# A change to a kernel

A Trainium2 kernel in Tile. Each change is traced through the code before it is run; then its result is given, and at the end why.

## The inputs

From the reference program:

~~~python
D_MODEL = 1024
BATCH = 1
SEQ = 1024
DEPTH = 2
F32 = jnp.float32
CTX_LEN = 256
GRID_W = 64
ATTN_W = 3 * D_MODEL // 4
ATTN_HEAD_DIM = 64
ATTN_HEADS = ATTN_W // (2 * ATTN_HEAD_DIM)
ATTN_QK_W = ATTN_HEADS * 2 * ATTN_HEAD_DIM
ATTN_V_W = ATTN_HEADS * 2 * ATTN_HEAD_DIM
F_W = D_MODEL - ATTN_W
F_GROUP_W = 64
F_GROUPS = F_W // F_GROUP_W
ATTN_IN_W = 2 * ATTN_QK_W + ATTN_V_W + F_W
Q_BLOCK = 128
ROPE_BASE = 10000.0
SSD_W = 3 * D_MODEL // 4
SSD_HEAD_DIM = 64
SSD_HEADS = SSD_W // SSD_HEAD_DIM
SSD_GROUPS = 2
SSD_STATE = 128
SSD_CHUNK = 128
XBC_W = SSD_W + 2 * SSD_GROUPS * SSD_STATE
DT_W = 2 * SSD_HEADS
S5_W = D_MODEL - SSD_W
S5_GROUP_W = 16
S5_GROUPS = S5_W // S5_GROUP_W
S5_STATE = 64
SSM_TAIL_W = XBC_W + DT_W + S5_W
SSM_IN_W = SSD_W + SSM_TAIL_W
CONV_K = 3
D_FF = 2816
ALPHA = (2 * DEPTH) ** 0.25
BETA = (8 * DEPTH) ** -0.25
N_EVEN = (DEPTH + 1) // 2
N_ODD = DEPTH // 2
LN_EPS = 1e-5
kernel_name = 'hybrid_diffattn_fnet_s5_ssd_block'
~~~

The reference program's inputs, by name, type and shape:

~~~text
x: float32 [1, 1024, 1024]
c: float32 [1, 1024]
ctx: float32 [1, 256, 1024]
c_ctx: float32 [1024]
ada_w: float32 [2, 1024, 6144]
ada_b: float32 [2, 6144]
ln_g: float32 [2, 2, 1024]
ln_b: float32 [2, 2, 1024]
ffn_w_up: float32 [2, 1024, 5632]
ffn_b_up: float32 [2, 5632]
ffn_conv_w: float32 [2, 3, 5632]
ffn_conv_b: float32 [2, 5632]
ffn_w_down: float32 [2, 2816, 1024]
ffn_b_down: float32 [2, 1024]
attn_w_in: float32 [1, 1024, 2560]
attn_lambda: float32 [1, 4, 64]
attn_subln_g: float32 [1, 128]
fourier_w: float32 [1, 4, 64, 64]
fourier_b: float32 [1, 256]
attn_w_out: float32 [1, 1024, 1024]
ssm_w_in: float32 [1, 1024, 2328]
ssd_conv_w: float32 [1, 3, 1280]
ssd_conv_b: float32 [1, 1280]
ssd_a_log: float32 [1, 2, 12]
ssd_dt_bias: float32 [1, 2, 12]
ssd_d: float32 [1, 12]
ssd_norm_g: float32 [1, 768]
s5_lambda_re: float32 [1, 2, 16, 64]
s5_lambda_im: float32 [1, 2, 16, 64]
s5_log_dt: float32 [1, 2, 16]
s5_b_re: float32 [1, 16, 64, 16]
s5_b_im: float32 [1, 16, 64, 16]
s5_c_re: float32 [1, 2, 16, 16, 64]
s5_c_im: float32 [1, 2, 16, 16, 64]
s5_d: float32 [1, 256]
s5_glu_w: float32 [1, 256, 256]
s5_glu_b: float32 [1, 256]
ssm_w_out: float32 [1, 1024, 1024]
~~~

## The kernel

This version passes the check below. Parts that the changes do not touch are left out, as marked.

~~~python
import math
from contextlib import ExitStack
import numpy as np
import concourse.bass as bass
import concourse.tile as tile
from concourse import mybir
from concourse.masks import make_identity
F32 = mybir.dt.float32
F32R = mybir.dt.float32r
AF = mybir.ActivationFunctionType
ALU = mybir.AluOpType
PSUM = bass.MemoryType.PSUM
DRAM = bass.MemoryType.DRAM
P = 128
D = 1024
KB = D // P
NLAT, NCTX = 1024, 256
NTOK = NLAT + NCTX
NTT = NTOK // P
# ... lines 20 to 23 left out
EPS_H = EPS / (ALPHA * ALPHA)
HEADS = 6
AW = 768
DFF = 2816
NFB = DFF // P
# ... lines 29 to 38 left out
    cs, sn = np.cos(ang).T, np.sin(ang).T
# ... lines 40 to 66 left out
def body(nc, tc, a, out):
    es = ExitStack()
    gp = es.enter_context(tc.tile_pool(name="gp", bufs=1))
    dp = es.enter_context(tc.tile_pool(name="dp", bufs=1, space=DRAM))
    V, S, G, T = nc.vector, nc.scalar, nc.gpsimd, nc.tensor
    dma = nc.sync.dma_start
    ident = gp.tile([P, P], F32, name="ident")
    make_identity(nc, ident)
    def fr(t):
        return t.bitcast(F32)
    def split(hi, lo, src, eng=None):
        S.activation(hi, src, AF.Copy)
        (eng or V).tensor_tensor(out=lo, in0=src, in1=fr(hi), op=ALU.subtract)
    def rsqrt(pool, out_, v, scale, eps, n, tag, V=V):
# ... lines 81 to 104 left out
        def __init__(self, eng):
            self.eng, self.q = eng, []
        def __getattr__(self, name):
            return lambda *a_, **k_: self.q.append((name, a_, k_))
        def run(self, n):
            while self.q:
                for _ in range(min(n, len(self.q))):
                    name, a_, k_ = self.q.pop(0)
                    getattr(self.eng, name)(*a_, **k_)
                yield
    class Rec:
        def __init__(self):
            self.q, self.live = [], False
# ... lines 118 to 127 left out
        def run(self, n):
            while self.q:
                for f, a_, k_ in self.q[:n]:
                    f(*a_, **k_)
                del self.q[:n]
                yield
            self.live = True
    def vexp(pool, out_, x, n, tag, V=V):
# ... lines 136 to 143 left out
        V.scalar_tensor_tensor(out=x, in0=k, scalar=-0.693359375, in1=x, op0=ALU.mult, op1=ALU.add)
        V.scalar_tensor_tensor(out=x, in0=k, scalar=2.12194440e-4, in1=x, op0=ALU.mult, op1=ALU.add)
# ... lines 146 to 149 left out
        V.tensor_tensor(out=y, in0=y, in1=x, op=ALU.mult)
        V.scalar_tensor_tensor(out=y, in0=y, scalar=1.0, in1=x, op0=ALU.add, op1=ALU.mult)
        V.tensor_scalar(q, k, 0.5, MAGIC, ALU.mult, ALU.add)
        V.tensor_scalar(q, q, MAGIC, None, ALU.subtract)
        V.tensor_tensor(out=k, in0=k, in1=q, op=ALU.subtract)
        V.tensor_scalar(q.bitcast(I32), q, 127.0, 8388608.0, ALU.add, ALU.mult)
        V.tensor_scalar(k.bitcast(I32), k, 127.0, 8388608.0, ALU.add, ALU.mult)
        V.scalar_tensor_tensor(out=y, in0=y, scalar=1.0, in1=q, op0=ALU.add, op1=ALU.mult)
        V.tensor_tensor(out=out_, in0=y, in1=k, op=ALU.mult)
    def vln(pool, out_, x, n, tag, V=V):
# ... lines 160 to 168 left out
        V.scalar_tensor_tensor(out=t, in0=x, scalar=-c, in1=t, op0=ALU.add, op1=ALU.mult)
        V.tensor_tensor(out=x, in0=t, in1=t, op=ALU.mult)
# ... lines 171 to 174 left out
        V.tensor_tensor(out=out_, in0=out_, in1=t, op=ALU.mult)
        V.scalar_tensor_tensor(out=out_, in0=out_, scalar=math.log(c), in1=q, op0=ALU.add, op1=ALU.add)
    psb = es.enter_context(tc.tile_pool(name="psb", bufs=1, space=PSUM))
    pst = es.enter_context(ExitStack())
    pp = pst.enter_context(tc.tile_pool(name="ps0", bufs=1, space=PSUM))
    def side_bank():
        return psb.tile([P, 512], F32, name="bg", bufs=2)
    def cols_from_rows(pool, bank, src_list, dst):
        pos, cur, cnt, groups = 0, [], 0, []
        for s_ in src_list:
# ... lines 185 to 213 left out
    mods_d = [dp.tile([2, 6 * D], F32, name=f"modsd{l}") for l in range(2)]
    def ada_silu(pool):
        st = pool.tile([2 * KB, P], F32, name="sst")
        dma(out=st[0:KB, :], in_=a['c_ctx'].rearrange("(n p) -> n p", p=P))
        dma(out=st[KB:2 * KB, :], in_=a['c'].rearrange("b (n p) -> (b n) p", p=P))
        s2 = pool.tile([2 * KB, P], F32, name="sst2")
        S.activation(s2, st, AF.Silu)
        pt = pp.tile([P, 512], F32, name="tr", bufs=2)
# ... lines 222 to 226 left out
    def ada_steps(pool, bank, l, chunks, dl, gap, one=False):
        src = a['ada_w'][l].rearrange("(k p) n -> p k n", p=P)
        ks = [0, None, None, 4] if one else [0, 4]
# ... lines 230 to 233 left out
        def load(i):
            c, k0 = steps[i]
            w[i] = pool.tile([P, 4, 512], F32, name="adaw", bufs=1 if one else dl)
            dma(out=w[i], in_=src[:, k0:k0 + 4, c * 512:(c + 1) * 512])
        def product(i):
            c, k0 = steps[i]
            if k0 == 0:
                pr[c] = bank()
                dma(out=bb[0:2, :], in_=a['ada_b'][l:l + 1, c * 512:(c + 1) * 512].broadcast_to([2, 512]))
            ada_product(pr[c], w.pop(i), k0)
        def add(c):
            rw[c] = pool.tile([P, 512], F32, name="adar")
            V.tensor_tensor(out=rw[c], in0=pr.pop(c), in1=bb, op=ALU.add)
# ... lines 247 to 284 left out
        V.tensor_tensor(out=bi, in0=sc, in1=b.unsqueeze(2).broadcast_to([P, KB, 2]), op=ALU.mult)
        V.tensor_tensor(out=bi, in0=bi, in1=modc[l][:, 8 * i:8 * (i + 1), :], op=ALU.add)
        V.tensor_tensor(out=sc, in0=sc, in1=g.unsqueeze(2).broadcast_to([P, KB, 2]), op=ALU.mult)
        return sc, bi
    def bc_row(pool, ap1, name, **kw):
        t = pool.tile([P, ap1.shape[1]], F32, name=name, **kw)
        dma(out=t, in_=ap1.broadcast_to([P, ap1.shape[1]]))
        return t
    def turned(psp, zt, q, nb=2):
        pt = psp.tile([P, 512], F32, name="tr", bufs=nb)
# ... lines 295 to 298 left out
    def emit_u(upool, psp, uh, ul, zt, tt, sc, bi, coff=0, defer=False, nb=2, by_tile=False, halves=(0, 1), there=None):
        st = 0 if tt < 2 else 1
# ... lines 301 to 319 left out
    def wload(pool, src, c0, n, tag, bufs_f=1, bufs_s=2):
        kb = src.shape[0] // P
        wf = pool.tile([P, kb, n], F32, name=tag + "f", bufs=bufs_f)
        dma(out=wf, in_=src.rearrange("(k p) n -> p k n", p=P)[:, :, c0:c0 + n])
        wh = pool.tile([P, kb, n], F32R, name=tag + "h", bufs=bufs_s)
        wl = pool.tile([P, kb, n], F32R, name=tag + "l", bufs=bufs_s)
        split(wh, wl, wf)
        return wh, wl
    def proj_fm(psp, wh, wl, c0, uh, ul, chunks, tag="mm", bufs=6):
        pts = [psp.tile([P, 512], F32, name=tag, bufs=bufs) for _ in chunks]
# ... lines 330 to 343 left out
    z_d = dp.tile([NTOK, D], F32, name="zd")
# ... lines 345 to 354 left out
        dma(out=d64, in_=a['k_dft64'].rearrange("w p n -> p w n"))
# ... lines 356 to 382 left out
        for _ in range(7):
            yield
        cw = fp.tile([P, 2, 2, P], F32, name="cw")
        pt = bank()
        for w_ in range(2):
# ... lines 388 to 393 left out
        for s_, (off, N, kd, ka) in enumerate(seqs):
# ... lines 395 to 467 left out
    def cmul(o, x, y, tmp, tmp2, V=V, G=G):
        V.tensor_tensor(out=tmp, in0=x[1], in1=y[1], op=ALU.mult)
        V.tensor_tensor(out=o[0], in0=x[0], in1=y[0], op=ALU.mult)
        V.tensor_tensor(out=o[0], in0=o[0], in1=tmp, op=ALU.subtract)
        G.tensor_tensor(out=tmp2, in0=x[1], in1=y[0], op=ALU.mult)
        G.tensor_tensor(out=o[1], in0=x[0], in1=y[1], op=ALU.mult)
        G.tensor_tensor(out=o[1], in0=o[1], in1=tmp2, op=ALU.add)
    def s5_tables(qp, tag):
        rec = Rec()
        V, S, G, T = [rec.of(e) for e in (nc.vector, nc.scalar, nc.gpsimd, nc.tensor)]
        lam_ = []
        for nm in ('s5_lambda_re', 's5_lambda_im'):
# ... lines 480 to 494 left out
        V.tensor_tensor(out=dl, in0=dtc, in1=lr, op=ALU.mult)
# ... lines 496 to 501 left out
        V.tensor_tensor(out=ph[:, 0], in0=dtc, in1=li, op=ALU.mult)
# ... lines 503 to 515 left out
        cs = qp.tile([P, 3, 16], F32, name="cs")
        S.activation(sn, ph, AF.Sin)
        V.tensor_scalar(kq, ph, -1.0, None, ALU.mult)
        V.tensor_tensor(out=ph, in0=ph, in1=kq, op=ALU.max)
# ... lines 520 to 526 left out
        V.tensor_tensor(out=Ap[0][:, :, 1], in0=mag, in1=cs[:, 0], op=ALU.mult)
        V.tensor_tensor(out=Ap[1][:, :, 1], in0=mag, in1=sn[:, 0], op=ALU.mult)
# ... lines 529 to 539 left out
        V.tensor_tensor(out=den, in0=lr, in1=lr, op=ALU.mult)
        V.tensor_tensor(out=w1_, in0=li, in1=li, op=ALU.mult)
        V.tensor_tensor(out=den, in0=den, in1=w1_, op=ALU.add)
        V.reciprocal(den, den)
        V.tensor_scalar(am1, ar, -1.0, None, ALU.add)
        for i, (u_, v_, op_) in enumerate(((am1, ai, ALU.add), (ai, am1, ALU.subtract))):
# ... lines 546 to 551 left out
        for i, nm in enumerate(('s5_b_re', 's5_b_im')):
# ... lines 553 to 559 left out
        for i, nm in enumerate(('s5_c_re', 's5_c_im')):
# ... lines 561 to 580 left out
        dma(out=dd, in_=a['s5_d'][0].rearrange("(g h) -> h g", h=16), allow_slow_non_contiguous=True)
        dg = qp.tile([16, 16, 16], F32, name="dg")
        V.tensor_tensor(out=dg, in0=dd.unsqueeze(2).broadcast_to([16, 16, 16]),
                        in1=ident[0:16, 0:16].unsqueeze(1).broadcast_to([16, 16, 16]), op=ALU.mult)
# ... lines 585 to 877 left out
        def step():
            units[0] += 1
            next(tabs, None)
            if units[0] % 2 == 0:
                next(streams[0], None)
            if units[0] % (3 if b == len(blocks) - 1 else 4) == 0:
                next(late, None)
# ... lines 885 to 946 left out
    with att as at:
# ... lines 948 to 953 left out
            def __init__(self, h, qt, ctx):
                self.h, self.ctx = h, ctx
                self.qs = [(qt, 0, NTOK)] + ([(ctx, NTOK, NCTX)] if ctx is not None else [])
                self.groups = [(0, 4), (4, 4), (8, 2 if ctx is None else 4)]
                self.s, self.p = [None, None], [[], []]
# ... lines 959 to 1040 left out
        def drip(n):
            for _ in range(min(n, len(chain.q))):
                name, a_, k_ = chain.q.pop(0)
                getattr(V, name)(*a_, **k_)
        oh = {}
        tiles = [Tl(h, q, {5: 0, 8: 1}.get(q)) for h in range(HEADS) for q in range(2, NTT)]
        with tc.manual_schedule():
# ... lines 1048 to 1062 left out
            for n in range(1, nn + 2):
# ... lines 1064 to 1108 left out
                if n == 4:
# ... lines 1110 to 1112 left out
                    wop = phw.enter_context(tc.tile_pool(name="wo0", bufs=1, side="right"))
                    woh, wol = [[wop.tile([P, D], F32R, name=f"wo{c}{k}") for k in range(8)] for c in "hl"]
                    pools[1] = ap_ = at.enter_context(tc.tile_pool(name="att", bufs=2))
# ... lines 1116 to 1157 left out
    def out_proj(l, tiles, coff, src, load_base, wts, uh, ul, sc, bi, dst, row_scale, y_src, pre, early=None, own=None, ahead=()):
        K = 8
        with tc.tile_pool(name=f"op{l}", bufs=1) as op, tc.manual_schedule():
            N = len(tiles)
# ... lines 1162 to 1168 left out
            def load(n):
                if own:
                    ots[n], ys[n] = own[n], own[n][:, AW:].rearrange("p (j n) -> p j n", j=2)
                    return
                if n < len(ahead):
                    ots[n], ys[n] = ahead[n]
                    return
                ots[n], ys[n] = row_tiles()
                load_rows(ots[n], ys[n], src, y_src, tiles[n] * P, coff)
# ... lines 1178 to 1191 left out
            def part(n, half, pt, ks):
                hc = slice(half * 512, half * 512 + 512)
# ... lines 1194 to 1197 left out
            def product(n, half):
                if n > 0:
                    pt = pp.tile([P, 512], F32, name="mm", bufs=4)
                    part(n, half, pt, range(K))
                    return pt
                if half == 0:
                    first.extend(pp.tile([P, 512], F32, name="mm", bufs=4) for _ in range(2))
                    for k in range(K):
                        for h in range(2):
                            part(0, h, first[h], [k])
                return first[half]
            def add(n, half, pt):
                hc = slice(half * 512, half * 512 + 512)
                V.scalar_tensor_tensor(out=pt, in0=pt, scalar=IALPHA, in1=gmix[0][:, hc], op0=ALU.mult, op1=ALU.mult)
                V.tensor_tensor(out=hts[n][:, hc], in0=hts[n][:, hc], in1=pt, op=ALU.add)
            load(0)
            load(1)
            if not own:
# ... lines 1216 to 1220 left out
            if own:
                load_h(0)
            if early:
                early(op)
            scale_rows(1)
            for n in range(N + 1):
                if n < N:
                    pt = product(n, 0)
                if n + 1 < N:
                    transpose_in(n + 1)
                    if own:
                        load_h(n + 1)
                if n + 2 < N:
                    load(n + 2)
                if n < N and tiles[n] == 0:
                    load_gmix(0)
                if n == N - 4:
                    pre.load()
                if n < N:
                    add(n, 0, pt)
                    bn_half(op, hts[n], 0, "a")
                    pt = product(n, 1)
                if n == N:
                    pre.product(0, uh, ul)
                fin = None
                if n > 0:
                    fin = emit_u(op, pp, uh, ul, hts[n - 1], tiles[n - 1], sc, bi, coff, True)
                if n == N:
                    for ci in range(1, len(pre.chunks)):
# ... lines 1250 to 1256 stand in the diff
                if n < N:
                    add(n, 1, pt)
                    bn_half(op, hts[n], 1, "a")
                    layer_norm(op, hts[n], "a")
                if n == N - 2:
                    pre.split()
                if fin:
                    fin()
    def up_mul(pt, w, uh, ul, k, o, n):
        for j, (w_, u_) in enumerate(((w[0], uh), (w[0], ul), (w[1], uh))):
            T.matmul(pt, lhsT=w_[:, k, :], rhs=u_[:, k, o:o + n], start=(k + j == 0), stop=(k == KB - 1 and j == 2))
    class FirstBlock:
        def __init__(self, pool, l, chunks):
            self.pool, self.src, self.chunks, self.pts = pool, a['ffn_w_up'][l], chunks, []
        def load(self):
            self.raw = self.pool.tile([P, KB, P], F32, name="wuf")
            dma(out=self.raw, in_=self.src.rearrange("(k p) n -> p k n", p=P)[:, :, 0:P])
        def split(self):
            self.hl = [self.pool.tile([P, KB, P], F32R, name="wus" + c) for c in "hl"]
            split(*self.hl, self.raw, eng=G)
        def product(self, ci, uh, ul):
            o, n = self.chunks[ci]
# ... lines 1279 to 1284 stand in the diff
    ph2 = ExitStack()
    up = ph2.enter_context(tc.tile_pool(name="up2", bufs=1))
    uh = up.tile([P, KB, NTOK], F32R, name="uh")
    ul = up.tile([P, KB, NTOK], F32R, name="ul")
    phf = ExitStack()
    pre = FirstBlock(phf.enter_context(tc.tile_pool(name="pre0", bufs=1)), 0, [(NCTX, 512)])
    def load_x(t, tt):
        dma(out=t, in_=x_tile(tt))
    out_proj(0, list(range(2, NTT)) + [0, 1], 0, o_d, load_x, (woh, wol), uh, ul, m1s, m1b, z_d, scale_o, yf_d, pre, ahead=ahead)
    phw.close()
    def conv_ffn(l, uh, ul, ntile, chunks, segs, yacc, pA, pB, pre, hold=1, fold=None, bg=None, nbg=0, dbank=None,
                 tail=None, order=None, ends=None, begin=lambda: None):
        W = segs[-1][2] + segs[-1][1] + 1
# ... lines 1298 to 1301 left out
        wu, wd = a['ffn_w_up'][l], a['ffn_w_down'][l]
        hb = [pB.tile([P, W], F32, name=f"hb{i}") for i in range(2)]
        NB = 2 * NFB
        wuf, wus, wdf, wds, cv, gs = {}, {0: pre.hl}, {}, {}, {}, {}
        def blk(b):
            return (b % 2) * NFB + b // 2
        def wu_load(b):
            if b < NB:
                wuf[b] = pre.pool.tile([P, KB, P], F32, name="wuf")
                dma(out=wuf[b], in_=wu.rearrange("(k p) n -> p k n", p=P)[:, :, blk(b) * P:(blk(b) + 1) * P])
        def wu_split(b):
            if b < NB:
                h, l_ = [(pre.pool, pB)[b % 2].tile([P, KB, P], F32R, name="wus" + c) for c in "hl"]
                split(h, l_, wuf.pop(b))
                wus[b] = (h, l_)
        def wd_load(fb):
            wdf[fb] = pB.tile([P, D], F32, name="wdf")
            dma(out=wdf[fb], in_=wd[fb * P:(fb + 1) * P, :])
            if fold is not None:
                G.tensor_tensor(out=wdf[fb], in0=wdf[fb], in1=fold, op=ALU.mult)
        def wd_split(fb):
            h, l_ = [pA.tile([P, D], F32R, name="wds" + c, bufs=hold) for c in "hl"]
            split(h, l_, wdf.pop(fb))
            wds[fb] = (h, l_)
        def up(b, after, unit, chunks=chunks):
# ... lines 1327 to 1329 left out
            for ci, (o, n) in enumerate(chunks):
                done = b == 0 and ci < len(pre.pts)
# ... lines 1332 to 1342 left out
        def part(ci):
            o, n = lchunks[ci]
            s0, sn, p0 = [sg for sg in segs if sg[0] <= o < sg[0] + sg[1]][0]
            lo = pos(o) - (o > s0)
            return lo - 1, pos(o) + n - 1 - (o + n < s0 + sn)
        def conv(b, rng=whole):
            vi, fc = b % 2, ffc[l][:, :, blk(b):blk(b) + 1]
            lo, hi = rng
            if b not in cv:
                cv[b] = pB.tile([P, W - 2], F32, name=f"cv{vi}")
            c = cv[b][:, lo:hi]
            S.activation(c, hb[vi][:, lo + 1:hi + 1], AF.Identity, bias=fc[:, 1], scale=fc[:, 3])
            V.scalar_tensor_tensor(out=c, in0=hb[vi][:, lo:hi], scalar=fc[:, 2], in1=c, op0=ALU.mult, op1=ALU.add)
            V.scalar_tensor_tensor(out=c, in0=hb[vi][:, lo + 2:hi + 2], scalar=fc[:, 4], in1=c, op0=ALU.mult, op1=ALU.add)
        def gated(fb, rng=whole, between=(lambda: None, lambda: None)):
            val, gate = [cv[2 * fb + i][:, rng[0]:rng[1]] for i in range(2)]
            S.activation(gate, gate, AF.Silu)
            between[0]()
            V.tensor_tensor(out=val, in0=val, in1=gate, op=ALU.mult)
            if fb not in gs:
                gs[fb] = [pA.tile([P, W - 2], F32R, name="g" + c, bufs=hold) for c in "hl"]
            hi, lo = [t[:, rng[0]:rng[1]] for t in gs[fb]]
            S.activation(hi, val, AF.Copy)
            between[1]()
            V.tensor_tensor(out=lo, in0=val, in1=fr(hi), op=ALU.subtract)
# ... lines 1368 to 1455 left out
    def gen_residual():
        gd = nc.gpsimd.dma_start
        with tc.tile_pool(name="bgr", bufs=1, side="right") as pool:
# ... lines 1459 to 1486 left out
    with tc.manual_schedule(), tc.tile_pool(name="ffa0", bufs=1) as pA, ExitStack() as zst:
# ... lines 1488 to 1669 left out
            def load(g):
                t = pool.tile(shape, F32, name=nm, bufs=2)
                dma(out=t, in_=src[:, :, g, :] if len(shape) == 3 else src[:, g, :])
                ld[nm, g] = t
# ... lines 1674 to 1786 left out
        def sums(k, bank=side_bank):
            if k >= 8:
                return
            pv = bank()
            for w_ in range(3):
                T.matmul(pv[:, :P], lhsT=da4[:, k, w_, :], rhs=tri[:, w_, :] if w_ < 2 else ident, start=(w_ == 0), stop=(w_ == 2))
            yield
            v4 = v4s[k] = pool.tile([P, P], F32R, name="v4", bufs=2)
            vf = pool.tile([P, P], F32, name="vf", bufs=2)
            V.tensor_copy(vf, pv[:, :P])
            S.activation(v4, vf, AF.Copy)
            yield
            for r in (32, 96):
                V.tensor_tensor(out=v4[r:r + 32], in0=vf[r:r + 32], in1=fr(v4)[r:r + 32], op=ALU.subtract)
            V.tensor_copy(lseg[k % 2][64:128], fr(v4)[64:128])
# ... lines 1802 to 1950 left out
        def finish(b):
            kind, j = blocks[b]
            if kind == 'u':
                for g in range(8):
                    dma(out=us_d[:, :, 8 * j + g].rearrange("t h c -> h t c"), in_=cx[b][g * 16:(g + 1) * 16, :NTOK].rearrange("p (t c) -> p t c", t=8))
            elif kind == 'x':
                c = cx[b] = ip.tile([P, 1282], F32, name="cx")
                i0 = 258 if j >= 8 else 0
                S.activation(c[:, i0:], hbx[:, 1 + i0:1283], AF.Identity, bias=xcc[:, 0, j:j + 1], scale=xcc[:, 2, j:j + 1])
                return finish_x(j, c, i0)
# ... lines 1961 to 2070 left out
    with tc.manual_schedule(), tc.tile_pool(name="sso", bufs=1) as so:
# ... lines 2072 to 2180 left out
    wos = phw.enter_context(tc.tile_pool(name="wos", bufs=1))
    wst, woh, wol = [], [], []
    def wo_load(k):
        if k < 8:
            wst.append(wos.tile([P, D], F32, name="w", bufs=4))
            dma(out=wst[k], in_=a['ssm_w_out'][0, k * P:(k + 1) * P, :])
    def wo_split(k, pool):
        sc = ngc[:, k:k + 1] if k < 6 else 1.0
        woh.append(pool.tile([P, D], F32R, name=f"woh{k}"))
        wol.append(pool.tile([P, D], F32R, name=f"wol{k}"))
# ... lines 2191 to 2194 left out
    with tc.manual_schedule(), tc.tile_pool(name="ss2", bufs=1) as so:
# ... lines 2196 to 2200 left out
        def taken(u):
# ... lines 2202 to 2208 left out
            for d in range(2):
                V.tensor_tensor(out=(t if d == 0 else po[1][:, :384]).rearrange("p (h e) -> p h e", e=64),
                                in0=po[d][:, :384].rearrange("p (h e) -> p h e", e=64),
                                in1=ea[:, k + 2, d * 12 + g * 6:d * 12 + g * 6 + 6].unsqueeze(2).broadcast_to([P, 6, 64]), op=ALU.mult)
# ... lines 2213 to 2215 left out
        def gate_out(k):
            yt, zt = yts[k], zts.pop(k)
            (V if k in (3, 7) else G).tensor_tensor(out=yt, in0=yt, in1=zt, op=ALU.mult)
            S.activation(zt, yt, AF.Square, accum_out=ssq[:, k:k + 1])
        def gen_tail():
            for _ in range(4):
                yield
            yield from wo_split(0, wos)
            wo_load(4)
            for _ in range(4):
                yield
            rsq = Drip(V)
            rsqrt(so, rs1[:, 0:4], ssq[:, 0:4], 1.0 / AW, EPS, 4, "s", rsq)
            yield from rsq.run(3)
# ... lines 2230 to 2233 left out
        for k in range(8):
            dma(out=yacc[k][:, AW:].rearrange("p (j n) -> p j n", j=2), in_=yg_d[:, :, k * P:(k + 1) * P].rearrange("j p n -> p j n"))
        add, side = None, gen_tail()
        for u in range(17):
# ... lines 2238 to 2242 left out
                gate_out(u // 2 - 1)
                z_load(u // 2 + 1)
            next(side, None)
        for _ in side:
            pass
    phs.close()
    m3s, m3b = mod_cols(1, 3, "m3", *ln_cols(1, 0))
    ph4 = ExitStack()
    up = ph4.enter_context(tc.tile_pool(name="up4", bufs=1, side="right"))
# ... lines 2252 to 2263 stand in the diff
        G.tensor_tensor(out=t, in0=t, in1=b2, op=ALU.add)
    def scale_g(ot, tt):
        ot = ot[:, :AW]
        S.activation(ot, ot, AF.Copy, scale=rs1[:, tt - 2:tt - 1])
    def early(op):
        for k in range(1, 8):
            for _ in wo_split(k, wop):
# ... lines 2271 to 2367 stand in the diff
        'ssm_w_in', 'ssd_conv_w', 'ssd_conv_b', 'ssd_a_log', 'ssd_dt_bias', 'ssd_d', 'ssd_norm_g', 's5_lambda_re',
        's5_lambda_im', 's5_log_dt', 's5_b_re', 's5_b_im', 's5_c_re', 's5_c_im', 's5_d', 's5_glu_w', 's5_glu_b',
        'ssm_w_out']
def kernel(**inputs):
    import concourse.bacc as _bacc
    from concourse.bass_utils import run_bass_kernel_spmd as _run
    nc = _bacc.Bacc("TRN2", target_bir_lowering=False, num_devices=1)
    arrays, args = {}, {}
    consts = host_constants()
    for name in _INS + list(consts):
# ... lines 2378 to 2380 left out
    out = nc.dram_tensor("out_0_dram", (1, NLAT, D), F32, kind="ExternalOutput").ap()
# ... lines 2382 to 2385 left out
~~~

## The check

Each version is built for the chip and then run in the instruction-level simulator with its race detector on. The run must end, and the outputs must be finite and agree with the reference within bounds. A version can fail by a data race, a semaphore race, a deadlock, NaN or inf, wrong values, a read of memory that it has not written, or a refusal by the build. The simulator fills memory that was never written with NaN and refuses most reads of bytes that still belong to an earlier tile. Tile gives a tile its slot at its first write; tiles of one tag take their slots in the order in which the code first writes them, while other ready work may be reordered; a deadlock over slots is found when the kernel is built. The race detector takes semaphore waits and drains, with what follows from them, as order. Queue order serves between TensorE's matmuls and transposes, except in the row-tile case below; on another engine it does not order a compute instruction's write after an earlier compute instruction's read, whatever the distance. It also counts as data races, when nothing orders them, two engines on one PSUM bank and 32-partition quadrant, reads included; two matmuls from different row tiles of one tiling mode into one bank and quadrant; and two Pool instructions in which different Q7 cores both read or both write the same 16 partitions, the cores being counted from each operand's start partition. A wait on an engine's compute instruction covers its earlier compute instructions. Most reads of SBUF or PSUM bytes last written under another tensor's name are refused, padding included.

## Change 1, to the kernel above

~~~diff
--- before.py
+++ after.py
@@ -1250,7 +1250,7 @@
                         pre.product(ci, uh, ul)
                 if n + 2 < N:
                     scale_rows(n + 2)
-                if n > 0 and not own:
+                if n > 0:
                     dma(out=dst[cols(n - 1), :], in_=hts[n - 1])
                 if n + 2 < N and not own:
                     load_h(n + 2)
@@ -1279,6 +1279,308 @@
             self.pts.append(pp.tile([P, 512], F32, name="mm", bufs=4))
             for k in range(KB):
                 up_mul(self.pts[ci][:, :n], self.hl, uh, ul, k, o, n)
+    class FirstPair:
+        def __init__(self, pool, l, chunks):
+            self.pool, self.src, self.chunks, self.pts = pool, a['ffn_w_up'][l].rearrange("(k p) n -> p k n", p=P), chunks, []
+        def load(self):
+            self.raw = [self.pool.tile([P, KB, P], F32, name="wu" + c) for c in "vg"]
+            for i in range(2):
+                dma(out=self.raw[i], in_=self.src[:, :, i * DFF:i * DFF + P])
+        def split(self):
+            self.hl = {}
+            for j, nm in enumerate(("a11", "a12")):
+                self.hl[nm] = [self.pool.tile([P, 4, P], F32R, name=nm + c) for c in "hl"]
+                split(*self.hl[nm], self.raw[0][:, 4 * j:4 * j + 4, :], eng=G)
+        def product(self, ci, uh, ul):
+            o, n = self.chunks[ci]
+            pt = pp.tile([P, 512], F32, name="mm", bufs=4)
+            self.pts.append(pt)
+            for j, nm in enumerate(("a11", "a12")):
+                quarter(pt[:, :n], self.hl[nm], [t[:, 4 * j:4 * j + 4, o:o + n] for t in (uh, ul)], j == 0, j == 1)
+    def quarter(pt, w, u, start, stop, step=lambda: None):
+        for k in range(4):
+            for j, (w_, u_) in enumerate(((w[0], u[0]), (w[0], u[1]), (w[1], u[0]))):
+                T.matmul(pt, lhsT=w_[:, k, :], rhs=u_[:, k, :], start=start and k + j == 0, stop=stop and k == 3 and j == 2,
+                         skip_group_check=True)
+            step()
+    def lat_up(l, uh, ul, c0, pre, g_d, gq, plain, dpool, ones_ahead):
+        w3 = a['ffn_w_up'][l].rearrange("(k p) n -> p k n", p=P)
+        W = NLAT + 2
+        h1, h2 = slice(c0, c0 + 512), slice(c0 + 512, c0 + 1024)
+        U = {nm: [t[:, ks, cs] for t in (uh, ul)] for nm, ks, cs in
+             (('b11', slice(0, 4), h1), ('b12', slice(0, 4), h2), ('b21', slice(4, 8), h1), ('b22', slice(4, 8), h2))}
+        tp = tc.tile_pool(name=f"tt{l}", bufs=1)
+        op = tc.tile_pool(name=f"uo{l}", bufs=1)
+        hp = tc.tile_pool(name=f"hc{l}", bufs=1)
+        rp = tc.tile_pool(name=f"ra{l}", bufs=1)
+        tpool, opool, hpool, rpool = [p.__enter__() for p in (tp, op, hp, rp)]
+        for nm in ('t2', 't3', 't4'):
+            U[nm] = [tpool.tile([P, 4, 512], F32R, name=nm + c) for c in "hl"]
+        U['t1'] = U['b12']
+        hb = [hpool.tile([P, W], F32, name="hb" + c) for c in "vg"]
+        for t in hb:
+            for c in (0, W - 1):
+                G.memset(t[:, c:c + 1], 0.0)
+        raw, A, ops, cv = {0: pre.raw}, {}, {}, {}
+        ops[0] = dict(pre.hl)
+        def load(n):
+            if n < NFB:
+                raw[n] = [pre.pool.tile([P, KB, P], F32, name="wu" + c) if n % 2 == 0 else rpool.tile([P, KB, P], F32, name="wu" + c) for c in "vg"]
+                for i in range(2):
+                    dma(out=raw[n][i], in_=w3[:, :, i * DFF + n * P:i * DFF + (n + 1) * P])
+        def src(n, nm):
+            if nm[0] == 'a':
+                return raw[n]['12'.index(nm[1])][:, 4 * '12'.index(nm[2]):4 * '12'.index(nm[2]) + 4, :]
+            return A[n, nm]
+        def summed(n, nm):
+            if n < NFB and n not in plain:
+                x, y, f = {'s1': ('a21', 'a22', ALU.add), 's2': ('s1', 'a11', ALU.subtract), 's3': ('a11', 'a21', ALU.subtract), 's4': ('a12', 's2', ALU.subtract)}[nm]
+                A[n, nm] = rpool.tile([P, 4, P], F32, name="s", bufs=3)
+                V.tensor_tensor(out=A[n, nm], in0=src(n, x), in1=src(n, y), op=f)
+        def hi(n, nm):
+            if n < NFB:
+                pool = pre.pool if nm in ('a11', 'a12') else opool
+                t = [pool.tile([P, 4, P], F32R, name=('s1' if nm == 'a21' else nm) + c) for c in "hl"]
+                ops.setdefault(n, {})[nm] = t
+                S.activation(t[0], src(n, nm), AF.Copy)
+        def lo(n, nm):
+            if n < NFB:
+                t = ops[n][nm]
+                V.tensor_tensor(out=t[1], in0=src(n, nm), in1=fr(t[0]), op=ALU.subtract)
+        def tap(n, i):
+            fc = ffc[l][:, :, i * NFB + n:i * NFB + n + 1]
+            cv[n, i] = hpool.tile([P, W - 2], F32, name="cv" + "vg"[i])
+            S.activation(cv[n, i], hb[i][:, 1:W - 1], AF.Identity, bias=fc[:, 1], scale=fc[:, 3])
+        def conv(n, i):
+            fc = ffc[l][:, :, i * NFB + n:i * NFB + n + 1]
+            for w_, s_ in ((2, 0), (4, 2)):
+                V.scalar_tensor_tensor(out=cv[n, i], in0=hb[i][:, s_:s_ + W - 2], scalar=fc[:, w_], in1=cv[n, i], op0=ALU.mult, op1=ALU.add)
+        def silu(n):
+            if n >= 0:
+                S.activation(cv[n, 1], cv[n, 1], AF.Silu)
+        def gated(n):
+            if n >= 0:
+                V.tensor_tensor(out=cv[n, 0], in0=cv[n, 0], in1=cv.pop((n, 1)), op=ALU.mult)
+                gq(out=g_d[n], in_=cv.pop((n, 0)))
+        def dst(i, t):
+            return hb[i][:, 1 + 512 * t:513 + 512 * t]
+        def snap(n, i, t, pt):
+            S.activation(dst(i, t), pt, AF.Identity, bias=ffc[l][:, 0, i * NFB + n:i * NFB + n + 1])
+        def add(i, t, pt):
+            V.tensor_tensor(out=dst(i, t), in0=dst(i, t), in1=pt, op=ALU.add)
+        def bank():
+            return pp.tile([P, 512], F32, name="mm", bufs=4)
+        def gen_sums(pool):
+            t1 = pool.tile([P, 4, 512], F32, name="t1f")
+            for k in range(4):
+                x = {}
+                for nm in ('b12', 'b22', 'b11', 'b21'):
+                    x[nm] = pool.tile([P, 512], F32, name="x" + nm)
+                    V.tensor_tensor(out=x[nm], in0=fr(U[nm][0])[:, k, :], in1=fr(U[nm][1])[:, k, :], op=ALU.add)
+                    if nm == 'b22':
+                        x['t3'] = pool.tile([P, 512], F32, name="xt3")
+                        V.tensor_tensor(out=x['t3'], in0=x['b22'], in1=x['b12'], op=ALU.subtract)
+                        S.activation(U['t3'][0][:, k, :], x['t3'], AF.Copy)
+                    yield
+                V.tensor_tensor(out=U['t3'][1][:, k, :], in0=x['t3'], in1=fr(U['t3'][0])[:, k, :], op=ALU.subtract)
+                V.tensor_tensor(out=t1[:, k, :], in0=x['b12'], in1=x['b11'], op=ALU.subtract)
+                yield
+                V.tensor_tensor(out=x['b22'], in0=x['b22'], in1=t1[:, k, :], op=ALU.subtract)
+                S.activation(U['t2'][0][:, k, :], x['b22'], AF.Copy)
+                V.tensor_tensor(out=x['b21'], in0=x['b21'], in1=x['b22'], op=ALU.subtract)
+                S.activation(U['t4'][0][:, k, :], x['b21'], AF.Copy)
+                yield
+                V.tensor_tensor(out=U['t2'][1][:, k, :], in0=x['b22'], in1=fr(U['t2'][0])[:, k, :], op=ALU.subtract)
+                V.tensor_tensor(out=U['t4'][1][:, k, :], in0=x['b21'], in1=fr(U['t4'][0])[:, k, :], op=ALU.subtract)
+                yield
+            while not free:
+                yield
+            for k in range(4):
+                S.activation(U['t1'][0][:, k, :], t1[:, k, :], AF.Copy)
+                yield
+                V.tensor_tensor(out=U['t1'][1][:, k, :], in0=t1[:, k, :], in1=fr(U['t1'][0])[:, k, :], op=ALU.subtract)
+        free = []
+        load(1)
+        with tc.tile_pool(name=f"tb{l}", bufs=1) as tb:
+            sums = gen_sums(tb)
+            step = lambda: next(sums, None)
+            for n in plain:
+                m = n + 1
+                last = m not in plain
+                def half(i, t, done=0):
+                    pt = pre.pts[t] if n == 0 and i == 0 and t < len(pre.pts) else bank()
+                    c = pre.chunks[t][1] if n == 0 and i == 0 and t < len(pre.pts) else 0
+                    if c < 512:
+                        for j in range(2):
+                            quarter(pt[:, c:], ops[n]['a%d%d' % (i + 1, j + 1)], [x[:, :, c:] for x in U['b%d%d' % (j + 1, t + 1)]], j == 0, j == 1, step)
+                    snap(n, i, t, pt)
+                if n == 0:
+                    for nm in ('a21', 'a22'):
+                        hi(0, nm)
+                        lo(0, nm)
+                    half(0, 0)
+                    half(0, 1)
+                    for nm in ('a11', 'a12'):
+                        hi(m, nm)
+                    tap(n, 0)
+                    for nm in ('a11', 'a12'):
+                        lo(m, nm)
+                    conv(n, 0)
+                    half(1, 1)
+                    half(1, 0)
+                else:
+                    silu(n - 1)
+                    half(0, 1)
+                    gated(n - 1)
+                    if last:
+                        for nm in ('s1', 's2', 's3'):
+                            summed(m, nm)
+                    half(1, 1)
+                    if last:
+                        free.append(1)
+                        for nm in ('s2', 's3'):
+                            hi(m, nm)
+                            lo(m, nm)
+                        summed(m, 's4')
+                        hi(m, 's4')
+                        lo(m, 's4')
+                    half(0, 0)
+                    for nm in ('a11', 'a12'):
+                        hi(m, nm)
+                    tap(n, 0)
+                    for nm in ('a11', 'a12'):
+                        lo(m, nm)
+                    conv(n, 0)
+                    half(1, 0)
+                load(n + 2)
+                tap(n, 1)
+                for nm in ('s1' if last else 'a21', 'a22'):
+                    hi(m, nm)
+                    lo(m, nm)
+                conv(n, 1)
+            for _ in sums:
+                pass
+        for n in range(len(plain), NFB):
+            m, w, end = n + 1, ops.pop(n), n == NFB - 1
+            if end:
+                rp.__exit__(None, None, None)
+                down = dpool()
+            X, Wb, Y, Z = [bank() for _ in range(4)]
+            quarter(X, w['a11'], U['b11'], True, True)
+            snap(n, 0, 0, X)
+            hi(m, 'a11')
+            silu(n - 1)
+            load(n + 2)
+            quarter(Wb, w['a12'], U['b21'], True, True)
+            lo(m, 'a11')
+            gated(n - 1)
+            summed(m, 's1')
+            hi(m, 'a12')
+            add(0, 0, Wb)
+            quarter(X, w['s2'], U['t2'], False, True)
+            lo(m, 'a12')
+            summed(m, 's2')
+            snap(n, 0, 1, X)
+            hi(m, 's2')
+            if end:
+                next(down)
+            quarter(Y, w['s1'], U['t1'], True, True)
+            lo(m, 's2')
+            summed(m, 's3')
+            snap(n, 1, 1, Y)
+            hi(m, 's1')
+            quarter(X, w['s3'], U['t3'], False, True)
+            lo(m, 's1')
+            if m < NFB:
+                summed(m, 's4')
+            snap(n, 1, 0, X)
+            hi(m, 's3')
+            add(1, 1, X)
+            if end:
+                next(down)
+            quarter(Y, w['s4'], U['b22'], False, True)
+            lo(m, 's3')
+            add(0, 1, Y)
+            hi(m, 's4')
+            tap(n, 0)
+            if end:
+                next(down)
+            quarter(Z, w['a22'], U['t4'], True, True)
+            lo(m, 's4')
+            conv(n, 0)
+            hi(m, 'a22')
+            add(1, 0, Z)
+            tap(n, 1)
+            lo(m, 'a22')
+            conv(n, 1)
+        def finish():
+            silu(NFB - 1)
+            gated(NFB - 1)
+        return down, finish, [hp, op, tp]
+    class Down:
+        def __init__(self, l, g_d, groups, hold):
+            self.l, self.g_d, self.groups, self.hold = l, g_d, groups, hold
+            self.seq = [(gi, fb) for gi in range(len(groups)) for fb in range(NFB)]
+            self.st, self.sl, self.nl, self.ns = {}, {}, 0, 0
+        def load(self):
+            q = self.nl
+            if q < len(self.seq):
+                self.nl += 1
+                gi, fb = self.seq[q]
+                t0, nt = self.groups[gi]
+                s = self.st[q] = [self.pool.tile([P, D], F32, name="wdf", bufs=2), self.pool.tile([P, 512], F32, name="gf", bufs=2)]
+                dma(out=s[1][:, :nt * P], in_=self.g_d[fb][:, t0 * P:(t0 + nt) * P])
+                dma(out=s[0], in_=a['ffn_w_down'][self.l, fb * P:(fb + 1) * P, :])
+        def split(self):
+            q = self.ns
+            if q < len(self.seq):
+                self.ns += 1
+                n = self.groups[self.seq[q][0]][1] * P
+                pool, i = self.slots[q % len(self.slots)]
+                w, g = self.st.pop(q)
+                t = self.sl[q] = [pool.tile([P, k], F32R, name=f"{nm}{i}") for nm, k in (("wdh", D), ("wdl", D), ("gh", 512), ("gl", 512))]
+                S.activation(t[2][:, :n], g[:, :n], AF.Copy)
+                S.activation(t[0], w, AF.Copy)
+                V.tensor_tensor(out=t[3][:, :n], in0=g[:, :n], in1=fr(t[2])[:, :n], op=ALU.subtract)
+                V.tensor_tensor(out=t[1], in0=w, in1=fr(t[0]), op=ALU.subtract)
+        def start(self):
+            self.pool = self.guard.__enter__()
+            self.slots = [(self.pool, i) for i in range(2)]
+            self.load()
+            self.load()
+            yield
+            self.split()
+            self.load()
+            yield
+            self.split()
+            self.load()
+            yield
+        def mul(self, pt, q, j, half, start, stop):
+            wh, wl, gh, gl = self.sl[q]
+            c, hc = slice(j * P, (j + 1) * P), slice(half * 512, half * 512 + 512)
+            for i, (g_, w_) in enumerate(((gh, wh), (gh, wl), (gl, wh))):
+                T.matmul(pt, lhsT=g_[:, c], rhs=w_[:, hc], start=start and i == 0, stop=stop and i == 2)
+        def run(self, bank, tile_done, step=lambda: None):
+            q = 0
+            for gi, (t0, nt) in enumerate(self.groups):
+                pts = [bank(i) for i in range(2 * nt)]
+                for fb in range(NFB - self.hold):
+                    for i in range(2 * nt):
+                        self.mul(pts[i], q, i // 2, i % 2, fb == 0, False)
+                        if i == 0 and self.ns < q + len(self.slots):
+                            self.load()
+                            self.split()
+                        step()
+                    q += 1
+                for i in range(2 * nt):
+                    for h in range(self.hold):
+                        self.mul(pts[i], q + h, i // 2, i % 2, False, h == self.hold - 1)
+                        if h == 0 and self.ns < q + len(self.slots):
+                            self.load()
+                            self.split()
+                        step()
+                    tile_done(t0 + i // 2, i % 2, pts[i])
+                q += self.hold
     gp = es.enter_context(tc.tile_pool(name="gp2", bufs=1))
     dt = gp.tile([P, NTT, 24], F32, name="dt")
     m1s, m1b = mod_cols(0, 3, "m1", *ln_cols(0, 0))
@@ -2252,12 +2554,12 @@
     uh = up.tile([P, KB, NLAT], F32R, name="uh")
     ul = up.tile([P, KB, NLAT], F32R, name="ul")
     phf = ExitStack()
-    pre = FirstBlock(phf.enter_context(tc.tile_pool(name="pre1", bufs=1, side="right")), 1, [(0, 512), (512, 256)])
+    pre = FirstPair(phf.enter_context(tc.tile_pool(name="pre1", bufs=1, side="right")), 1, [(0, 512), (512, 256)])
     wop = phw.enter_context(tc.tile_pool(name="wo1", bufs=1))
     ln2 = []
     def load_h2(t, tt):
         if not ln2:
-            ln2.extend([bc_row(pre.pool, a['ln_g'][0, 1:2, :], "wush"), bc_row(pre.pool, a['ln_b'][0, 1:2, :], "wusl")])
+            ln2.extend([bc_row(pre.pool, a['ln_g'][0, 1:2, :], "wuv"), bc_row(pre.pool, a['ln_b'][0, 1:2, :], "wug")])
         g2, b2 = ln2
         dma(out=t, in_=z2_d[tt * P:(tt + 1) * P, :])
         G.tensor_tensor(out=t, in0=t, in1=g2, op=ALU.mult)
@@ -2271,97 +2573,113 @@
                 pass
             wo_load(k + 4)
         rsqrt(op, rs1[:, 4:8], ssq[:, 4:8], 1.0 / AW, EPS, 4, "s")
-    out_proj(1, list(range(2, NTT)), NCTX, None, load_h2, (woh, wol), uh, ul, m3s, m3b, None, scale_g, None, pre, early, own=yacc)
+    out_proj(1, list(range(2, NTT)), NCTX, None, load_h2, (woh, wol), uh, ul, m3s, m3b, z_d, scale_g, None, pre, early, own=yacc)
     phw.close()
-    yp = phy.enter_context(tc.tile_pool(name="yb1", bufs=1))
-    gate, g2, b2 = [yp.tile([P, D], F32, name=nm) for nm in ("g5", "g2", "b2")]
-    with tc.manual_schedule(), tc.tile_pool(name="ffa1", bufs=1) as pA, tc.tile_pool(name="ffb1", bufs=1) as pB:
-        def start():
-            dma(out=gate, in_=mods_d[1][1:2, 5 * D:6 * D].broadcast_to([P, D]))
-            r = bc_row(yp, a['ffn_b_down'][1:2, :], "r1")
+    phy.close()
+    g1_d = dp.tile([NFB, P, NLAT], F32, name="g1d")
+    with tc.manual_schedule():
+        dn = Down(1, g1_d, [(0, 4), (4, 4)], 3)
+        def dpool():
+            dn.guard = tc.tile_pool(name="dn1", bufs=1)
+            return dn.start()
+        starter, finish_up, left = lat_up(1, uh, ul, 0, pre, g1_d, nc.gpsimd.dma_start, (0, 1), dpool, None)
+        finish_up()
+        phf.close()
+        ph4.close()
+        dn2 = tc.tile_pool(name="dm1", bufs=1, side="right")
+        p2 = dn2.__enter__()
+        dn.slots += [(p2, i) for i in range(2, 5)]
+        epg = tc.tile_pool(name="ep1", bufs=1, side="right")
+        ep = epg.__enter__()
+        gate, g1, r, g2, b2 = [ep.tile([P, D], F32, name=nm) for nm in ("gate", "g1", "r", "g2", "b2")]
+        for t, src in ((gate, mods_d[1][1:2, 5 * D:6 * D]), (r, a['ffn_b_down'][1:2, :]), (g1, a['ln_g'][1, 0:1, :]), (g2, a['ln_b'][1, 0:1, :]), (b2, a['ln_b'][1, 1:2, :])):
+            nc.gpsimd.dma_start(out=t, in_=src.broadcast_to([P, D]))
+        hs = {}
+        def load_z(t):
+            if t < 8 and t not in hs:
+                hs[t] = ep.tile([P, D], F32, name="z", bufs=5)
+                nc.gpsimd.dma_start(out=hs[t], in_=z_d[(t + 2) * P:(t + 3) * P, :])
+        def resid(t):
+            G.tensor_tensor(out=hs[t], in0=hs[t], in1=g1, op=ALU.mult)
+            yield
+            G.tensor_tensor(out=hs[t], in0=hs[t], in1=r, op=ALU.add)
+            yield
+        def gen_resid():
+            for t in range(4):
+                load_z(t)
             G.tensor_scalar(gate, gate, IALPHA, None, ALU.mult)
-            g1, lb = [pA.tile([P, D], F32, name="g" + c, bufs=3) for c in "hl"]
-            for t, src in ((g1, a['ln_g'][1, 0:1, :]), (lb, a['ln_b'][1, 0:1, :])):
-                nc.gpsimd.dma_start(out=t, in_=src.broadcast_to([P, D]))
-            first.extend((g1, r, lb))
-        def gen_res1():
-            g1, r, lb = first
             G.tensor_tensor(out=r, in0=r, in1=gate, op=ALU.mult)
-            G.tensor_tensor(out=r, in0=r, in1=lb, op=ALU.add)
-            yield
-            for ti in range(8):
-                G.tensor_tensor(out=yacc[ti], in0=yacc[ti], in1=g1, op=ALU.mult)
-                yield
-            for j in range(27):
-                if j // 9 > 0 and 0 <= j % 9 - 1 - 4 * (j // 18) < 4:
-                    ti = j % 9 - 1
-                    G.tensor_tensor(out=yacc[ti], in0=yacc[ti], in1=r, op=ALU.add)
-                yield
-            for t, src in ((g2, a['ln_g'][1, 1:2, :]), (b2, a['ln_b'][1, 1:2, :])):
-                dma(out=t, in_=src.broadcast_to([P, D]))
-                yield
-        first = []
-        ends = {}
-        conv_ffn(1, uh, ul, 8, [(0, 512), (512, 512)], [(0, 1024, 1)], yacc, pA, pB, pre, 3, fold=gate, bg=gen_res1(), nbg=9,
-                 dbank=dbank, ends=ends, begin=start)
-        last = ends['down']
-        junk = pB.tile([P, D], F32, name="wdf")
-        st2 = [pB.tile([P, 8], F32, name=f"tst{i}") for i in range(5)]
+            yield
+            G.tensor_tensor(out=r, in0=r, in1=g2, op=ALU.add)
+            nc.gpsimd.dma_start(out=g2, in_=a['ln_g'][1, 1:2, :].broadcast_to([P, D]))
+            yield
+            for t in range(5):
+                yield from resid(t)
+                load_z(t + 4) if t == 0 else None
+        st2 = [ep.tile([P, 8], F32, name=f"tst{i}") for i in range(5)]
         chain = Drip(V)
         def drip(n):
             for _ in range(min(n, len(chain.q))):
                 name, a_, k_ = chain.q.pop(0)
                 getattr(V, name)(*a_, **k_)
         def finish(ti):
-            h = yacc[ti]
+            h = hs[ti]
             S.activation(h, h, AF.Copy, scale=st2[4][:, ti:ti + 1])
             G.tensor_tensor(out=h, in0=h, in1=b2, op=ALU.add)
             dma(out=out[0, ti * P:(ti + 1) * P, :], in_=h)
-        def sums(ti):
-            h = yacc[ti]
-            for half in range(2):
-                hc = slice(half * 512, half * 512 + 512)
-                V.scalar_tensor_tensor(out=h[:, hc], in0=h[:, hc], scalar=1.0, in1=last(ti, half), op0=ALU.mult, op1=ALU.add,
-                                       accum_out=st2[half][:, ti:ti + 1])
-                if half == 0 and ti > 0:
+        def factors(ti):
+            ts = slice(ti, ti + 1)
+            rsqrt(ep, st2[4][:, ts], st2[3][:, ts], 1.0 / D, EPS_H, 1, f"t{ti % 2}", chain)
+        def scaled(ti):
+            V.scalar_tensor_tensor(out=hs[ti], in0=hs[ti], scalar=st2[2][:, ti:ti + 1], in1=g2, op0=ALU.add, op1=ALU.mult)
+        def finish_now(ti, n):
+            for q in range(n):
+                hc = slice(q * D // n, (q + 1) * D // n)
+                h = hs[ti][:, hc]
+                V.scalar_tensor_tensor(out=h, in0=h, scalar=st2[4][:, ti:ti + 1], in1=b2[:, hc], op0=ALU.mult, op1=ALU.add)
+                dma(out=out[0, ti * P:(ti + 1) * P, hc], in_=h)
+        def tile_done(ti, half, pt):
+            h, hc = hs[ti], slice(half * 512, half * 512 + 512)
+            V.tensor_tensor(out=pt, in0=pt, in1=gate[:, hc], op=ALU.mult)
+            V.scalar_tensor_tensor(out=h[:, hc], in0=h[:, hc], scalar=1.0, in1=pt, op0=ALU.mult, op1=ALU.add,
+                                   accum_out=st2[half][:, ti:ti + 1])
+            if half == 0:
+                if ti > 0:
                     if ti == 7:
                         finish(5)
                     drip(1)
                     scaled(ti - 1)
                 drip(2)
+                return
+            drip(2)
             tc_ = slice(ti, ti + 1)
             V.tensor_scalar(st2[2][:, tc_], st2[0][:, tc_], st2[1][:, tc_], -1.0 / D, ALU.add, ALU.mult)
             drip(1)
             S.activation(junk, h, AF.Square, bias=st2[2][:, tc_], accum_out=st2[3][:, tc_])
-        def factors(ti):
-            ts = slice(ti, ti + 1)
-            rsqrt(pB, st2[4][:, ts], st2[3][:, ts], 1.0 / D, EPS_H, 1, f"t{ti % 2}", chain)
-        def scaled(ti):
-            if ti < 4:
-                S.activation(yacc[ti], yacc[ti], AF.Identity, bias=st2[2][:, ti:ti + 1])
-                G.tensor_tensor(out=yacc[ti], in0=yacc[ti], in1=g2, op=ALU.mult)
-            else:
-                V.scalar_tensor_tensor(out=yacc[ti], in0=yacc[ti], scalar=st2[2][:, ti:ti + 1], in1=g2, op0=ALU.add, op1=ALU.mult)
-        def finish_now(ti, n):
-            for q in range(n):
-                hc = slice(q * D // n, (q + 1) * D // n)
-                h = yacc[ti][:, hc]
-                V.scalar_tensor_tensor(out=h, in0=h, scalar=st2[4][:, ti:ti + 1], in1=b2[:, hc], op0=ALU.mult, op1=ALU.add)
-                dma(out=out[0, ti * P:(ti + 1) * P, hc], in_=h)
-        for ti in range(8):
-            sums(ti)
             drip(20)
             if 1 < ti < 7:
                 finish(ti - 2)
             factors(ti)
+            if ti < 4:
+                load_z(ti + 4)
+            if 1 < ti < 4:
+                more.append(resid(ti + 3))
+        more = [gen_resid()]
+        units = [0]
+        def step():
+            units[0] += 1
+            if units[0] % 8 == 0 and more:
+                if next(more[0], 'end') == 'end':
+                    more.pop(0)
+        banks = [("mm", 4)] * 4 + [("tr", 2)] * 2
+        junk = ep.tile([P, D], F32, name="junk")
+        dn.run(lambda i: pp.tile([P, 512], F32, name=banks[i][0], bufs=banks[i][1]) if i < 6 else side_bank(), tile_done, step)
+        drip(20)
         finish_now(6, 1)
-        drip(2)
         scaled(7)
-        drip(20)
         finish_now(7, 2)
-    phy.close()
-    phf.close()
-    ph4.close()
+        for p in (epg, dn2, dn.guard, *left):
+            p.__exit__(None, None, None)
     es.close()
 _INS = ['x', 'c', 'ctx', 'c_ctx', 'ada_w', 'ada_b', 'ln_g', 'ln_b', 'ffn_w_up', 'ffn_b_up', 'ffn_conv_w', 'ffn_conv_b',
         'ffn_w_down', 'ffn_b_down', 'attn_w_in', 'attn_lambda', 'attn_subln_g', 'fourier_w', 'fourier_b', 'attn_w_out',
~~~

### Trace

1. Hunks in order.
   - Hunk 1: `if n > 0 and not own:` becomes `if n > 0:`, so layer 1 also stores `hts[n - 1]` into `dst`.
   - Hunk 2: adds `FirstPair` (tags `wuv`, `wug`, `a11h/l`, `a12h/l` in the pre pool, banks `mm`), `quarter`, `lat_up` (a seven-product block scheme; pools `tt`, `uo`, `hc`, `ra`, `tb`) and `Down` (tags `wdf`, `gf`, `wdh0..gl4`).
   - Hunk 3: `pre` becomes `FirstPair` in pool `pre1`, `bufs=1`. The rows `g2`, `b2` in `load_h2` move from names `wush`, `wusl` to `wuv`, `wug`.
   - Hunk 4: `out_proj(1, ...)` gets `dst=z_d`. The layer-1 FFN is replaced by `lat_up` plus `Down`, with `g1_d` in DRAM, pool `ep1` and a new tail.

2. Algebra of the new products. `s1=a21+a22`, `s2=s1-a11`, `s3=a11-a21`, `s4=a12-s2`; `t1=b12-b11`, `t3=b22-b12`, `t2=b22-t1`, `t4=b21-t2`.
   - (0,0): `snap(n, 0, 0, X)` is a11·b11 and Wb adds a12·b21. Correct.
   - (0,1): the snap of X is a11b11+s2t2, and Y adds s1t1+s4b22. Correct.
   - (1,1): the snap of Y is s1t1, and X adds a11b11+s2t2+s3t3. Correct.
   - (1,0): the snap of X plus Z, which is a22(b21-t2). The sign of `t4` is reversed against the usual form, and so is the addition. Correct.
   - Each quadrant gets one `snap`, so one bias.

3. PSUM flags. `quarter(X, w['a11'], U['b11'], True, True)` starts the bank. The later X products pass start False. Does another group clear X's bits in between? Wb, Y and Z are separate tiles of `mm` with 4 buffers, and two live tiles do not share a bank, so the bits stay set and the products add.
   - In `half`, with n=0, i=0, t=1, `c` is 256 and columns 256:512 start a group in a bank whose columns 0:256 are complete. The Trainium skill's page on PSUM says that `first_mm` clears bits over the bank, not data. Nothing more is added to columns 0:256, so they hold.
   - With t=0, `c` is 512 and no product is issued. `pre.product(0)` covered all eight k-blocks through `a11` and `a12`.

4. `b12` is overwritten by `t1` while `free` gates it. In plain n=1, `half(0, 1)` and `half(1, 1)` read `b12`, then `free.append(1)` lets the generator reach the copy into `U['t1']`. `half(0, 0)` and `half(1, 0)` read b11 and b21 only. The dependence on earlier reads is Tile's to order. This closes.

5. Tag `s`, `bufs=3`, in the last plain step: s1, s2 and s3 are written, s2 and s3 are split, then `summed(m, 's4')` is written while s1 is still waiting for its split. Is a slot free? s3 has had its `hi` and `lo`, and allocation takes from a free pool, so s3's slot can serve. In steady trips `lo(m, 's1')` precedes s4. No cycle shows here.

6. Hunk 3, the rows. `ln2.extend([bc_row(pre.pool, a['ln_g'][0, 1:2, :], "wuv"), bc_row(pre.pool, a['ln_b'][0, 1:2, :], "wug")])`. `bc_row` makes `pool.tile([P, 1024], F32, name=name)`, 4096 bytes per partition. `FirstPair.load` makes `self.pool.tile([P, KB, P], F32, name="wu" + c) for c in "vg"`, also 4096 bytes, names `wuv` and `wug`, same pool, `bufs=1`. The sizes agree. Is the last read of `g2`, `b2` ahead of the first write of the raw weights?

7. The loop by hand, `tiles = range(2, 10)`, so N=8, and `own=yacc` is set.
   - Before the loop: `load_h(0)` writes g2 and b2 into the slots of `wuv` and `wug`, as `load_base` is `load_h2`.
   - n=0: `load_h(1)`. n=3: `load_h(4)`.
   - n=4: `load_h(5)`, then `if n == N - 4: pre.load()` is true. It creates `wuv` and `wug` anew and writes them by `dma(out=self.raw[i], ...)` on the sync queue. This needs the only slot of each tag.
   - n=5: `load_h(6)`, which runs `g2, b2 = ln2`, a sync DMA from `z2_d`, then `G.tensor_tensor(out=t, in0=t, in1=g2, op=ALU.mult)` and the add of b2.
   - n=6: `load_h(7)`, again reading g2 and b2; `pre.split()` follows at n == N - 2 = 6.
   So both old tiles have readers for two more trips after the new tiles are first written.

8. Was the same collision present before? The old rows used `wush` and `wusl`, which are first rewritten by `FirstBlock.split` at n=6, after `load_h(7)` in that trip. The old raw weights had their own tag `wuf`. The old order closed; the rename moved the rewrite from n=6 to n=4.

9. What the builder meets. The slot of old `wuv` is released only after all its accessors, the last being the Pool multiply of `load_h(7)`. `out_proj` runs under `tc.manual_schedule()`, so the raw DMA stands in the sync stream before the z2 loads of rows 6 and 7. The raw DMA waits for the release, the release waits for Pool work on rows 6 and 7, and that work waits for z2 DMAs behind the raw DMA on the same sync queue. That is a cycle over slots. The body of `load_h` is left out; the `own` calls and the `load_base` argument are what the printed lines show. Could reordering break the cycle? It would need the later z2 DMAs moved ahead of the raw one, which a manual order does not offer.

10. Hunk 1 with `dst=z_d`: rows `cols(n - 1)` are written and `load_z` reads `(t + 2) * P`. With `coff=NCTX`, whether `cols` subtracts the offset is in left-out lines, so nothing is claimed.

11. Tail: `resid(t)` computes h·g1 + r, where r is ffn_b·gate plus `ln_b`. `g2` first holds `ln_b[1, 0]` and is added to r, then is reloaded as `ln_g[1, 1]`; Tile orders that write after the read. Tag `z` has 5 buffers: tiles 0-3, then tile 4; tile 5 reuses a slot at `tile_done(1)`. `finish(0)` comes at ti=2, but `load_z(5)` is written at ti=1 when h0..h4 are all live: `if ti < 4: load_z(ti + 4)` gives tile 4 at ti=0, already in `hs`, and tile 5 at ti=1. Does its write on the Pool DMA queue wait on `finish(0)`, whose add is on Pool behind it? `finish(0)` runs in `tile_done(2, 1)`, later in Pool order than `load_z(5)`. This looks like a second slot cycle of the same kind, met later.

12. Weighing. The first fault met is step 7's: one-buffer tags `wuv` and `wug` are claimed at n=4 while g2 and b2 are needed at n=5 and n=6. Step 11's cycle on tag `z` lies later and would fail the same way. Values in steps 2 to 4 are sound. The forecast is that the build finds a deadlock over slots.

Verdict before the run: it deadlocks (chance of passing: 4 in 100).

### Result

The version deadlocked.

~~~text
DeadlockException: Deadlock detected!
Tile wuv_19794 (needed by I-19796, InstDMACopy from kernel.py::1288) is waiting for a slot of tag 'wuv' (without tag= or offset=, a tile's tag is its name) of pool 'pre1' (bufs=1); all of that tag's slots are held by wuv_19252.
If the tiles on a line above must be live at the same time, raise bufs= for their tag or give some of them another tag.
  line 2700, in kernel: with tile.TileContext(nc) as tc:
~~~

## Trying a fix

Steps 7 and 9 found it: `wuv_19794`, written by I-19796, waits for the only slot, held by row `wuv_19252`. Half rows fit tags `a11h` to `a12l`, rewritten after row 7. Also mended: step 11's early `z` load, absent `resid(7)`, and `Down.run` loading before splitting.

~~~diff
--- before.py
+++ after.py
@@ -1569,6 +1569,6 @@
                         self.mul(pts[i], q, i // 2, i % 2, fb == 0, False)
                         if i == 0 and self.ns < q + len(self.slots):
+                            self.split()
                             self.load()
-                            self.split()
                         step()
                     q += 1
@@ -1577,6 +1577,6 @@
                         self.mul(pts[i], q + h, i // 2, i % 2, False, h == self.hold - 1)
                         if h == 0 and self.ns < q + len(self.slots):
+                            self.split()
                             self.load()
-                            self.split()
                         step()
                     tile_done(t0 + i // 2, i % 2, pts[i])
@@ -2560,9 +2560,12 @@
     def load_h2(t, tt):
         if not ln2:
-            ln2.extend([bc_row(pre.pool, a['ln_g'][0, 1:2, :], "wuv"), bc_row(pre.pool, a['ln_b'][0, 1:2, :], "wug")])
+            for key, nm in (('ln_g', "a11"), ('ln_b', "a12")):
+                ln2.append([bc_row(pre.pool, a[key][0, 1:2, j * 512:(j + 1) * 512], nm + "hl"[j]) for j in range(2)])
         g2, b2 = ln2
         dma(out=t, in_=z2_d[tt * P:(tt + 1) * P, :])
-        G.tensor_tensor(out=t, in0=t, in1=g2, op=ALU.mult)
-        G.tensor_tensor(out=t, in0=t, in1=b2, op=ALU.add)
+        for j in range(2):
+            th = t[:, j * 512:(j + 1) * 512]
+            G.tensor_tensor(out=th, in0=th, in1=g2[j], op=ALU.mult)
+            G.tensor_tensor(out=th, in0=th, in1=b2[j], op=ALU.add)
     def scale_g(ot, tt):
         ot = ot[:, :AW]
@@ -2661,7 +2664,6 @@
                 finish(ti - 2)
             factors(ti)
-            if ti < 4:
-                load_z(ti + 4)
-            if 1 < ti < 4:
+            if 1 < ti < 5:
+                load_z(ti + 3)
                 more.append(resid(ti + 3))
         more = [gen_resid()]
~~~

The raw weights now have `wuv` and `wug` alone, and the 2048-byte half rows add no space. Each `z` load follows the `finish` that frees its slot. `resid(7)` gets its two operations at units 336 and 344, before tile 7 at 349. The risks are the left-out `cols`, the length of `rsqrt` against `drip(20)`, and a further fault in `lat_up` that the build stop hid; a pass is likelier than not. Chance of passing: 66 in 100.

The patched version passed the check.

The run confirms the half rows, the later `z` loads and `resid(7)` together; no hunk was tested alone, and the patched version was not run on a chip. The patch cures the fault. It issues `z` loads 5 to 7 one tile later, each after the `finish` that frees its slot. "Each `z` load follows the `finish` that frees its slot" holds for tiles 5 to 7; tiles 0 to 4 take fresh slots. The swap in `Down.run` is not proven necessary.

## Why change 1 failed

A new tile in a one-buffer tag waits until every access of the tile before it is done; the message states the wait, and the queue leg comes from the code, under `tc.manual_schedule()`. Before the change the rows sat in `wush` and `wusl`, first rewritten by `split` at n = 6, after `load_h(7)`.

By the code, tag `z` fails in the same way: all five slots are held at `load_z(5)`, whose DMA stands on the Pool queue ahead of the add in `finish(0)`. Beside it stands a fault of values: `resid(7)` was never appended, so tile 7 would have missed its factor `g1` and its addend `r`.

On a chip. The build stops while the instructions are being ordered, so no program exists and nothing reaches a chip.

The trace in hindsight. Step 7 decided it by running n = 4, 5 and 6 by hand, and step 9 closed the cycle. Step 8 rightly located the change as a move of the rewrite from n = 6 to n = 4. Step 10 rested on left-out lines and claimed nothing; the pass agrees with rows of `z_d` that match `load_z`. Step 11's second cycle was not run alone, but the code supports it. That step stopped short of the residuals: `if 1 < ti < 4` appends those of tiles 5 and 6 only. The patched version leaves the block products and the tag `s` order of steps 2 to 5 as they were, so its pass bears those out in the simulator.

To carry over. When a change puts a tile into a tag that other tiles use, find the first write that needs a slot still held. In straight code, without a Tile loop, `If`, `tc.block()` or `tc.tile_critical()` section, if the holder's last access comes earlier in program order, that wait by itself adds no cycle. If it comes later, check whether an access still due stands behind that write in its queue, or waits for work that does, especially under a manual schedule. Then count that each tile gets every step that its neighbours get.
